# A change to a kernel

A Trainium2 kernel in raw Bass. Each change is traced through the code before it is run; then its result is given, and at the end why.

## The inputs

From the reference program:

~~~python
D_MODEL = 1024
BATCH = 1
SEQ = 512
DEPTH = 2
DEC_BATCH = 8
DEC_SEQ = 1
PAST_LEN = 1024
PAGE_SIZE = 128
N_HEADS = 16
QK_NOPE = 64
QK_ROPE = 32
V_HEAD = 64
Q_LORA = 384
KV_LORA = 256
ROPE_THETA = 10000.0
ATTN_SCALE = (QK_NOPE + QK_ROPE) ** -0.5
Q_BLOCK = 128
POOL_WINDOWS = (2, 4, 8, 16)
N_POOL_GROUPS = len(POOL_WINDOWS)
POOL_GROUP_WIDTH = D_MODEL // N_POOL_GROUPS
POOL_CTX = max(POOL_WINDOWS) - 1
N_EXPERTS = 16
N_EXPERT_GROUPS = 4
EXPERTS_PER_GROUP = N_EXPERTS // N_EXPERT_GROUPS
TOP_K = 2
D_EXPERT = 512
N_MIXERS = 2
N_MLA_LAYERS = (DEPTH + 1) // 2
N_POOL_LAYERS = DEPTH // 2
ALPHA = (2 * DEPTH) ** 0.25
BETA = (8 * DEPTH) ** -0.25
LN_EPS = 1e-5
RMS_EPS = 1e-6
kernel_name = 'mla_pool_hybrid_shared_router_moe_deepnorm_step'
~~~

The reference program's inputs, by name, type and shape:

~~~text
x_prompt: float32 [1, 512, 1024]
x_sample: float32 [8, 1, 1024]
cache_ckv: float32 [1, 80, 128, 256]
cache_krope: float32 [1, 80, 128, 32]
state_pool: float32 [1, 8, 15, 1024]
page_table: int32 [8, 8]
w_dq: float32 [1, 1024, 384]
g_q: float32 [1, 384]
w_uq: float32 [1, 384, 1536]
w_dkv: float32 [1, 1024, 288]
g_kv: float32 [1, 256]
w_uk: float32 [1, 256, 16, 64]
w_uv: float32 [1, 256, 16, 64]
w_o: float32 [1, 1024, 1024]
w_pool: float32 [1, 4, 256, 256]
pool_scale: float32 [1, 1024]
w_router: float32 [1024, 16]
router_bias: float32 [16]
w_gate: float32 [2, 16, 1024, 512]
w_up: float32 [2, 16, 1024, 512]
w_down: float32 [2, 16, 512, 1024]
ln1_g: float32 [2, 1024]
ln1_b: float32 [2, 1024]
ln2_g: float32 [2, 1024]
ln2_b: float32 [2, 1024]
~~~

## The kernel

This version passes the check below. Parts that the changes do not touch are left out, as marked.

~~~python
from contextlib import ExitStack
import numpy as np
import concourse.bass as bass
from concourse import mybir
D = 1024
SEQ = 512
DB = 8
TOK = SEQ + DB
P = 128
NT = SEQ // P + 1
KD = D // P
H, NOPE, ROPE, VH = 16, 64, 32, 64
PAIRS = H // 2
QL, KVL = 384, 256
MQ, MKV = QL // P, KVL // P
# ... lines 16 to 21 stand in the diff
WINDOWS = (2, 4, 8, 16)
ALPHA = 4.0 ** 0.25
SCALE = HQ ** -0.5
LN_EPS, RMS_EPS = 1e-5, 1e-6
BIG = 1e30
HALF = TOK // 2
# ... lines 28 to 36 left out
AXX = mybir.AxisListType.X
def rows_of(i):
    return P if i < NT - 1 else DB
def constants():
    parts, place, at = [], {}, 0
    def put(name, a, *dims):
        nonlocal at
        full = np.zeros((P, int(np.prod(a.shape[1:]))), np.float32)
        full[:a.shape[0]] = a.reshape(a.shape[0], -1)
        parts.append(full)
        place[name] = (at, dims or a.shape[1:])
        at += full.shape[1]
# ... lines 49 to 62 left out
    def natural(t):
        out = np.zeros((P, NT, half), np.float32)
        for j in range(NT):
            out[:rows_of(j), j] = t[P * j:P * j + rows_of(j)]
        return out
# ... lines 68 to 74 stand in the diff
    for g, w in enumerate(WINDOWS):
        for c in range(BAND):
            for r in range(max(0, c - w + 1), min(P, c + 1)):
                band[r, 0, g, c] = 1.0 / min(c + 1, w)
# ... lines 79 to 95 left out
    put("real_row", (i < DB).astype(np.float32)[:, None])
    put("no_row", (i >= DB).astype(np.float32)[:, None])
    put("over_k", rowwise(np.arange(NOV)))
    put("even_k", rowwise(np.arange(0, NOV, 2)))
# ... lines 100 to 105 stand in the diff
    with ctx:
        def sem(name):
            return ctx.enter_context(nc.semaphore(name))
        def sb(name, shape, dt=F32):
            return ctx.enter_context(nc.sbuf_tensor(name, shape, dt))
# ... lines 111 to 117 stand in the diff
        arena = sb("arena", [P, 15152])
        PS = ctx.enter_context(nc.psum_tensor("PS", [P, 4096], F32))
        def view(buf, off, *dims):
            n = int(np.prod(dims))
            ap = buf[:, off:off + n]
            if len(dims) == 2:
                return ap.rearrange("p (a b) -> p a b", a=dims[0])
            if len(dims) == 3:
                return ap.rearrange("p (a b c) -> p a b c", a=dims[0], b=dims[1])
            return ap
        def const(name):
            off, dims = place[name]
# ... lines 130 to 133 left out
        def bank(b, *dims, off=0):
            return view(PS, 512 * b + off, *(dims or (512,)))
        ident, ones, before = const("ident"), const("ones"), const("before")
        rope_q, cos_k, sin_k = const("rope_q"), const("cos_k"), const("sin_k")
        causal, own_sample = const("causal"), const("own_sample")
        band, band_s, own_s = const("band"), const("band_s"), const("own_s")
        slot0, slot_over, steps = const("slot0"), const("slot_over"), const("steps")
        before_e, earlier, prefer = const("before_e"), const("earlier"), const("prefer")
# ... lines 142 to 147 left out
        R0, R1 = ring
# ... lines 149 to 161 left out
        probT = view(R1, 2048, 2, 512)
        wqn = view(R1, 6936, MQ, 2 * HQ)
        wuq = view(R1, 7512, MQ, 256)
        wuk = view(R1, 8280, MKV, P)
# ... lines 166 to 185 stand in the diff
        qr = view(arena, 14936, DB, H)
        xe = [view(arena, 768 * s, CAP // 32, D // 4) for s in range(2)]
        xeT = [view(arena, 2048 + 768 * s, KD, CAP) for s in range(2)]
        sg = [view(arena, 3584 + 384 * s, KF, CAP) for s in range(2)]
# ... lines 190 to 224 left out
        rsum = view(small, 44, 8)
        rinv = view(small, 52, 8)
        s_mneg, s_sum, s_inv = view(small, 60, 1), view(small, 61, 1), view(small, 62, 1)
        bn = view(small, 66, NT, 12)
# ... lines 229 to 236 stand in the diff
        ZSTEP = -(-(TILES + 2) // (PAIRS - 2))
        xs = nc.dram_tensor("expert_rows", (ZSTEP * (PAIRS - 2) * CAP, D), F32).ap()
        yd = nc.dram_tensor("expert_out", (TILES * CAP, D), F32).ap()
        c_ld, wdq_ld, wdkv_ld, gain_ld, wuv_ld, router_ld, wo_ld = (
            sem(n) for n in ("c_ld", "wdq_ld", "wdkv_ld", "gain_ld", "wuv_ld", "router_ld", "wo_ld"))
        x_ld = [sem(f"x_ld{i}") for i in range(NT)]
# ... lines 243 to 249 stand in the diff
        latent_st = sem("latent_st")
        passed = sem("passed")
        pool_out = sem("pool_out")
        xt_ps = sem("xt_ps")
        xt_ev = [sem("xt_ev_dve"), sem("xt_ev_act")]
        cq_ps, cq_copied, cq_squared, cq_sum, rq_std, cq_done = (
            sem(n) for n in ("cq_ps", "cq_copied", "cq_squared", "cq_sum", "rq_std", "cq_done"))
        kraw_zero, kv_ps, kv_ss, kv_std, kv_ready, kr_ready, ck_ps, ck_ev = (
            sem(n) for n in ("kraw_zero", "kv_ps", "kv_ss", "kv_std", "kv_ready", "kr_ready",
                             "ck_ps", "ck_ev"))
        dve_step = sem("dve_step")
        wq_even, wq_odd, q_ps, q_ev, for_act, act_ev = (
            sem(n) for n in ("wq_even", "wq_odd", "q_ps", "q_ev", "for_act", "act_ev"))
        s_ps, min_set, exp_set, t_ps, o_ps, rinv_set, o_ev = (
            sem(n) for n in ("s_ps", "min_set", "exp_set", "t_ps", "o_ps", "rinv_set", "o_ev"))
        pt_ev = [sem("pt_ev_dve"), sem("pt_ev_act")]
        ql_ps, qb_set, tp_ps, sc_ps, new_masked, smin_set, sexp_set, sinv_set = (
            sem(n) for n in ("ql_ps", "qb_set", "tp_ps", "sc_ps", "new_masked", "smin_set",
                             "sexp_set", "sinv_set"))
        tp_ev = [sem("tp_ev_dve"), sem("tp_ev_act")]
        spT_ps, spT_ev, pv_ps, onat_set, ol_ps, ol_ev, uv_ps, uv_ev = (
            sem(n) for n in ("spT_ps", "spT_ev", "pv_ps", "onat_set", "ol_ps", "ol_ev", "uv_ps", "uv_ev"))
        mix_ps = sem("mix_ps")
        ln_z, ln_out = ([sem(f"{n}_{L}") for L in range(2)] for n in ("ln_z", "ln_out"))
        ln_agg, ln_std, ln_rstd, ln_nrm, ln_gam = (sem(n) for n in ("ln_agg", "ln_std", "ln_rstd", "ln_nrm", "ln_gam"))
        turn_ps, turn_ev = sem("turn_ps"), sem("turn_ev")
        lg_zero, lg_ps, lg_exp, sel_set, cnt_ps, idx_set, tab_set, scat, xscaled = (
            sem(n) for n in ("lg_zero", "lg_ps", "lg_exp", "sel_set", "cnt_ps", "idx_set", "tab_set",
                             "scat", "xscaled"))
        gath = [sem(f"gath{s}") for s in range(3)]
        diag_set, sum_ps, last_gath3, last_gath4 = (sem(n) for n in ("diag_set", "sum_ps", "last_gath3", "last_gath4"))
        last_gath, last_rows = gath + [last_gath3, last_gath4], (96, 96, 64, 32, 32)
        def expert_sems(L):
            two = ("wg_ld", "wu_ld", "wd_ld", "xe_ld", "y_st", "gate_ps", "up_ps", "down_ps")
            one = ("xeT_set", "sg_set", "h_set", "yT_set", "back_ps", "y_set")
            return {n: [sem(f"{n}{s}_{L}") for s in range(2)] for n in two} | {n: sem(f"{n}_{L}") for n in one}
        S = [expert_sems(0), expert_sems(1)]
# ... lines 287 to 290 left out
        page_bank = [4, 5, 3]
# ... lines 292 to 295 left out
        def hold(eng, s, value):
            eng.wait_ge(s, value)
            if not isinstance(value, int):
                eng.sem_inc(passed, 1)
        @block.sync
        def _(sp):
            sp.dma_start(C[:, 0:P], t["consts"][:, 0:P]).then_inc(x_ld[0], 16)
            for i in range(4):
# ... lines 304 to 310 stand in the diff
            sp.dma_start(gkv, bcast(t["g_kv"][0])).then_inc(gain_ld, 16)
            sp.dma_start(page_ids[0:1, :], t["page_table"].rearrange("b n -> (b n)").unsqueeze(0)).then_inc(pt_ld, 16)
            def load_pair(j):
                sp.dma_start(wqn, t["w_uq"][0].rearrange("(m p) n -> p m n", p=P)[:, :, bass.ds(2 * HQ * j, 2 * HQ)]
# ... lines 315 to 319 left out
            sp.dma_start(wr[:, :, :], t["w_router"].rearrange("(k p) n -> p k n", p=P)).then_inc(router_ld, 16)
# ... lines 321 to 328 left out
            for i in range(4):
                sp.dma_start(t["o_ckv_p"][0, 0, P * i:P * (i + 1), :], ckv[:, i, :]).then_inc(latent_st, 16)
                sp.dma_start(t["o_kr_p"][0, 0, P * i:P * (i + 1), :], krot[:, i, :]).then_inc(latent_st, 16)
            sp.dma_start(t["o_ckv_s"][0, :, 0, :], ckv[0:DB, 4, :]).then_inc(latent_st, 16)
            sp.dma_start(t["o_kr_s"][0, :, 0, :], krot[0:DB, 4, :]).then_inc(latent_st, 16)
            sp.dma_start(t["o_pool_s"][0, :, 0:CTX - 1, :], t["state_pool"][0, :, 1:CTX, :]).then_inc(out_st, 16)
# ... lines 335 to 348 stand in the diff
                sp.wait_ge(wq_odd, j)
                sp.wait_ge(for_act, 4 * j - 2)
                load_pair(j)
                sp.dma_start(xs[bass.ds(ZSTEP * CAP * (j - 2), ZSTEP * CAP), :].rearrange("(a p) d -> p a d", p=CAP),
# ... lines 353 to 364 stand in the diff
                    sp.wait_ge(*gate_free)
                sp.dma_start(wg[s], t["w_gate"][L, bass.ds(e, 1), :, :].rearrange("a (p k) f -> p (a k) f", p=P)
                             ).then_inc(q["wg_ld"][s], 16)
                if up_free:
                    sp.wait_ge(*up_free)
                sp.dma_start(wu[s], t["w_up"][L, bass.ds(e, 1), :, :].rearrange("a (p k) f -> p (a k) f", p=P)
                             ).then_inc(q["wu_ld"][s], 16)
                if down_free:
                    sp.wait_ge(*down_free)
                sp.dma_start(wd[s], t["w_down"][L, bass.ds(e, 1), :, :].rearrange("a (k p) d -> p (a k) d", p=P)
                             ).then_inc(q["wd_ld"][s], 16)
# ... lines 376 to 382 stand in the diff
                    sp.wait_ge(S[0]["xe_ld"][1], 64 * (nh + 1))
                    sp.dma_start(pscale, bcast(t["pool_scale"][0])).then_inc(st_ld, 16)
                    sp.dma_start(state[0:DB * CTX, :], t["state_pool"][0].rearrange("b c d -> (b c) d")).then_inc(st_ld, 16)
                    for slot, rows in ((0, 64), (1, 64), (2, 32)):
                        sp.wait_ge(gath[slot], rows)
# ... lines 388 to 406 left out
        def _(pe):
# ... lines 408 to 511 left out
            def attend(p, odd, par, meanwhile):
                def turned(i):
# ... lines 514 to 570 left out
            def latent_q():
                pe.wait_ge(ln_z[0], 4)
                for j in range(PAIRS):
                    for c in range(MKV):
                        for at in (0, 64):
# ... lines 576 to 643 stand in the diff
                            last = nc.tensor.matmul(bank(3, PAIRS, DB, 2, off=256)[at:at + 64, j, :, :],
                                                    wuv[:, c, P * j + at:P * j + at + 64], olat[:, c, :, 2 * j:2 * j + 2],
                                                    start=(c == 0), stop=(c == MKV - 1))
# ... lines 647 to 698 left out
            def router(L, i):
# ... lines 700 to 703 left out
                pe.wait_ge(turn_ev, turns[0])
                if i == 0:
                    pe.wait_ge(lg_zero, L + 1)
# ... lines 707 to 713 stand in the diff
            def counts(L):
                pe.wait_ge(sel_set, L + 1)
                nc.tensor.matmul(bank(6, NT * E, off=128), before, r_sel, start=True, stop=True)
                last = nc.tensor.matmul(bank(6, NT * E, off=208), ones, r_sel, start=True, stop=True)
                last.then_inc(cnt_ps, 1)
            def experts(L):
# ... lines 720 to 767 left out
                nh = pe.value_load(n_half[0:1, 0:1], min_val=E // 2, max_val=TILES // 2)
                with pe.Fori(0, nh) as u:
                    for s in range(2):
                        tile(u, s)
# ... lines 772 to 787 stand in the diff
            mix(0, 4)
            router(0, 4)
            counts(0)
# ... lines 791 to 830 left out
        def _(pool_e):
# ... lines 832 to 844 left out
            with pool_e.Fori(1, PAIRS) as j:
                hold(pool_e, wqn_ld, 16 * (j + 1))
                hold(pool_e, q_ps, 4 * j - 2)
# ... lines 848 to 861 stand in the diff
                    hold(pool_e, gb_ld[L][1], 32)
# ... lines 863 to 875 stand in the diff
                q = S[L]
                hold(pool_e, idx_set, 2 * (L + 1))
                hold(pool_e, zero_st, 16 * (PAIRS - 1))
                hold(pool_e, ln_out[L], NT)
                for i in range(NT):
                    for idx in (idx_a, idx_b):
                        pool_e.indirect_dma_start(
                            xs[:, :], bass.IndirectOffsetOnAxis(ap=idx[0:rows_of(i), i:i + 1], axis=0),
                            X[0:rows_of(i), i, :], None).then_inc(scat, 16)
                hold(pool_e, scat, 160 * (L + 1))
                if L == 0:
                    hold(pool_e, q["xeT_set"], 1)
                    pool_e.dma_start(gb[:, 0, :], bcast(t["ln1_g"][1])).then_inc(gb_ld[1][0], 16)
                    pool_e.dma_start(gb[:, 1, :], bcast(t["ln1_b"][1])).then_inc(gb_ld[1][0], 16)
# ... lines 890 to 893 left out
                def gather(i):
# ... lines 895 to 897 left out
                    for idx, y in ((idx_a, ya), (idx_b, yb)):
                        pool_e.indirect_dma_start(y[s][0:n, :], None, yd[:, :],
                                                  bass.IndirectOffsetOnAxis(ap=idx[0:n, i:i + 1], axis=0)).then_inc(gath[s], 16)
# ... lines 901 to 925 left out
        def _(act):
# ... lines 927 to 931 left out
            for n in range(2 * MQ):
                act.wait_ge(cq_copied, n + 1)
                part = (slice(None), n // 2, slice(HALF * (n % 2), HALF * (n % 2 + 1)))
                nc.scalar.activation(sq[part], cq[part], ACT.Square).then_inc(cq_squared, 1)
            act.wait_ge(c_ld, 16)
            for i in range(NT):
# ... lines 938 to 945 left out
                if i == 0:
                    for hf in range(2):
                        act.wait_ge(cq_sum, hf + 1)
                        nc.scalar.activation(rq[:, HALF * hf:HALF * (hf + 1)], bank(hf, HALF), ACT.Sqrt, scale=1.0 / QL,
                                             bias=rms_eps).then_inc(rq_std, 1)
# ... lines 951 to 963 left out
            def exps(p, par):
                for i in (3, 2, 1, 0):
                    act.wait_ge(min_set, 8 * p + 4 * par + scored(i))
                    c = 4 * par + i
                    nc.scalar.activation(prob[:, i, 0:P * (i + 1)], score(i), ACT.Exp, scale=-1.0,
                                         bias=mneg[:, c:c + 1], accum_out=rsum[:, c:c + 1]).then_inc(exp_set, 1)
            def take_probs(p, par, i):
                act.wait_ge(t_ps, 8 * p + 4 * par + 4 - i)
                nc.scalar.activation(probT[:, 1, 0:P * (i + 1)], bank(6, P * (i + 1)), ACT.Copy).then_inc(pt_ev[1], 1)
            def take_heads(p, n):
                act.wait_ge(for_act, n)
                nc.scalar.activation(oT[:, bass.ds(p, 1), 0:SEQ], bank(7, 1, SEQ), ACT.Copy).then_inc(act_ev, 1)
# ... lines 976 to 1000 left out
            def take_turn(dst, src_dims, cols=None):
                n = turns[0]
                turns[0] += 1
                act.wait_ge(turn_ps, n + 1)
                src = bank(turn_bank[n % 3], *src_dims)
                nc.scalar.activation(dst, src if cols is None else src[:, :, 0:cols], ACT.Copy).then_inc(turn_ev, 1)
            def deviation(L, which, k, i=None):
# ... lines 1008 to 1010 left out
                nc.scalar.activation(std[0:n, i:i + 1], mv[0:n, i, 1:2], ACT.Sqrt, bias=ln_eps[0:n, :]).then_inc(ln_std, 1)
            def normalise(L, i):
                n = rows_of(i)
                deviation(L, 1, i)
                act.wait_ge(ln_rstd, i + 1)
                nc.scalar.activation(X[0:n, i, :], X[0:n, i, :], ACT.Identity, scale=rstd[0:n, i:i + 1],
# ... lines 1017 to 1023 stand in the diff
                    for c in range(4):
                        act.dma_start(xe[s][32 * c:32 * (c + 1), :, :],
                                         xs[first, 256 * c:256 * (c + 1)].rearrange("(a j) d -> j a d", j=32)
                                         ).then_inc(q["xe_ld"][s], 16)
                act.wait_ge(lg_ps, L + 1)
                nc.scalar.activation(r_exp, bank(6, NT * E), ACT.Exp, scale=-1.0).then_inc(lg_exp, 1)
                act.wait_ge(tab_set, 2 * L + 2)
                nh = act.value_load(n_half[0:1, 0:1], min_val=E // 2, max_val=TILES // 2)
                act.sem_inc(q["y_set"], 1)
                for s in range(2):
                    act.sem_inc(q["y_st"][s], 16)
# ... lines 1035 to 1037 left out
                for i in range(NT):
                    n = rows_of(i)
                    nc.scalar.activation(X[0:n, i, :], X[0:n, i, :], ACT.Copy, scale=ALPHA).then_inc(xscaled, 1)
                def store(tl, s, count):
                    act.wait_ge(q["back_ps"], tl + 2)
                    act.wait_ge(q["y_st"][s], count)
                    nc.scalar.activation(ys[s][0:CAP, 0:512], bank(4)[0:CAP, :], ACT.Copy).then_inc(q["y_set"], 1)
                    act.wait_ge(q["y_set"], 2 * tl + 4)
                    act.dma_start(yd[bass.ds(CAP * tl, CAP), :], ys[s][0:CAP, :]).then_inc(q["y_st"][s], 16)
                def tile(u, s, more):
# ... lines 1048 to 1055 left out
                    nc.scalar.activation(yT[:, 0:4, :], bank(4, 4, CAP), ACT.Copy).then_inc(q["yT_set"], 1)
                tile(0, 0, False)
                tile(0, 1, True)
                with act.Fori(1, nh) as u:
# ... lines 1060 to 1091 stand in the diff
            deviation(0, 0, 4)
            take_rows(0, 4)
            experts(0)
            for step in range(2 * NT + 1):
# ... lines 1096 to 1114 left out
        def _(dve):
            chain = [0]
            def link(ins):
                chain[0] += 1
                ins.then_inc(dve_step, 1)
                dve.wait_ge(dve_step, chain[0])
            def mark(ins):
                chain[0] += 1
                ins.then_inc(dve_step, 1)
# ... lines 1124 to 1130 left out
            for i in range(NT):
                dve.wait_ge(xt_ps, 2 * i + 1)
                v.tensor_copy(XT[:, 0:4, P * i:P * i + rows_of(i)], bank((2 * i) % 4, 4, P)[:, :, 0:rows_of(i)]).then_inc(xt_ev[0], 1)
# ... lines 1134 to 1138 left out
            for i in range(NT):
# ... lines 1140 to 1147 left out
                if i >= 1 and i <= MQ:
                    m = i - 1
                    ins = v.scalar_tensor_tensor(out=cq[:, m, :], in0=cq[:, m, :], scalar=gq[:, m:m + 1], in1=rq,
# ... lines 1151 to 1166 left out
            v.tensor_copy(kT[1][0:64, :], ckT[0:64, 2, 0:SEQ]).then_inc(kr_ready, 1)
            def take_q(j, parity, hf, n):
# ... lines 1169 to 1172 left out
                ins = v.tensor_tensor(qT[parity][:, HALF * hf:HALF * (hf + 1)], ps, tab, ALU.mult)
                if hf:
# ... lines 1175 to 1178 left out
                    ins = v.tensor_tensor(qr[hi, :, bass.ds(2 * j + parity, 1)], ps[hi, c].unsqueeze(2),
                                          tab[hi, c].unsqueeze(2), ALU.mult)
                ins.then_inc(q_ev, 1)
# ... lines 1182 to 1192 left out
            def head_out(p, par):
                dve.wait_ge(exp_set, 8 * p + 4 * par + 4)
                v.reciprocal(rinv[:, 4 * par:4 * par + 4], rsum[:, 4 * par:4 * par + 4]).then_inc(rinv_set, 1)
                dve.wait_ge(rinv_set, 2 * p + par + 1)
                dve.wait_ge(o_ps, 2 * p + par + 1)
                v.tensor_tensor(osb[:, :, VH * par:VH * (par + 1)], bank(3, 4, VH, off=256 * par),
                                rinv[:, 4 * par:4 * par + 4].unsqueeze(2).to_broadcast([P, 4, VH]), ALU.mult).then_inc(o_ev, 1)
# ... lines 1200 to 1206 left out
                    head_out(p, par)
            for par in range(2):
                for hf in range(2):
                    take_q(0, par, hf, 2 * par + hf + 1)
# ... lines 1211 to 1260 stand in the diff
                    ins = v.tensor_copy(oT[part, :, SEQ:TOK].unsqueeze(3), bank(3, PAIRS, DB, 2, off=256)[part, :, :, e:e + 1])
                ins.then_inc(uv_ev, 1)
            def stats(L, which, i):
# ... lines 1264 to 1266 left out
                if which == 0:
                    dve.wait_ge(mix_ps, NT * L + i + 1)
                    if i < NT - 1:
                        v.scalar_tensor_tensor(out=x, in0=x, scalar=ALPHA, in1=view(PS, 1024 * (i % 2), D)[0:n, :],
                                               op0=ALU.mult, op1=ALU.add).then_inc(ln_z[L], 1)
                    else:
                        for g in range(4):
                            part = X[0:n, i, 256 * g:256 * (g + 1)]
                            ins = v.scalar_tensor_tensor(out=part, in0=part, scalar=ALPHA,
                                                         in1=bank(0, 256)[32 * g:32 * g + n, :], op0=ALU.mult, op1=ALU.add)
                        ins.then_inc(ln_z[L], 1)
                else:
# ... lines 1279 to 1283 left out
                    v.scalar_tensor_tensor(out=x, in0=yb[s][0:n, :], scalar=cb[0:n, i:i + 1], in1=x,
                                           op0=ALU.mult, op1=ALU.add).then_inc(ln_z[L], 1)
                dve.wait_ge(ln_z[L], k)
                for c in range(2):
                    ins = v.bn_stats(bn[0:n, i, 6 * c:6 * c + 6], X[0:n, i, 512 * c:512 * (c + 1)])
# ... lines 1289 to 1466 left out
            for i in range(NT - 1):
                v.tensor_scalar(diag[:, i, 0, :], ident, ca[:, i:i + 1], None, ALU.mult)
                ins = v.tensor_scalar(diag[:, i, 1, :], ident, cb[:, i:i + 1], None, ALU.mult)
            ins.then_inc(diag_set, 1)
            experts(1)
            def last_norm(k, i, halves):
                n = rows_of(i)
                x = X[0:n, i, :]
                for c in range(2):
                    ins = v.bn_stats(bn[0:n, i, 6 * c:6 * c + 6], halves[c])
# ... lines 1477 to 1479 left out
                src = x if i == 4 else view(PS, 512 * sum_at[i], D)
# ... lines 1481 to 1503 left out
def kernel(**inputs):
# ... lines 1505 to 1507 left out
    consts, place = constants()
# ... lines 1509 to 1518 left out
~~~

## The check

Each version is built for the chip and then run in the instruction-level simulator with its race detector on. The run must end, and the outputs must be finite and agree with the reference within bounds. A version can fail by a data race, a semaphore race, a deadlock, NaN or inf, wrong values, a read of memory that it has not written, or a refusal by the build. The simulator fills memory that was never written with NaN and refuses most reads of bytes that still belong to an earlier tile.

## Change 1, to the kernel above

~~~diff
--- before.py
+++ after.py
@@ -16,6 +16,8 @@
 HQ = NOPE + ROPE
 PAGE, NPAGES, NPHYS = 128, 8, 80
 PAST = PAGE * NPAGES
+BATCHES = DB // 2
+LATE = P + 64
 E, GROUPS, EPG, F = 16, 4, 4, 512
 KF = F // P
 CTX = 15
@@ -68,7 +70,11 @@
     put("cos_k", natural(cos))
     put("sin_k", natural(sin))
     put("causal", np.concatenate([np.zeros((P, SEQ - P)), np.where(i[None, :] > i[:, None], BIG, 0.0)], 1))
-    put("own_sample", np.broadcast_to(np.where(np.eye(DB) > 0, 0.0, BIG)[None], (H, DB, DB)))
+    own = np.full((P, BATCHES, DB), BIG)
+    for u in range(BATCHES):
+        for ab in range(2):
+            own[32 * ab:32 * ab + 32, u, 2 * u + ab] = 0.0
+    put("own_sample", own)
     band = np.zeros((P, 2, 4, BAND), np.float32)
     band_s = np.zeros((DB * CTX, 4, DB), np.float32)
     own_s = np.zeros((DB, 4, DB), np.float32)
@@ -100,6 +106,8 @@
     put("expert", rowwise(e))
     put("ln_eps", np.full((P, 1), LN_EPS))
     put("rms_eps", np.full((P, 1), RMS_EPS))
+    put("fold4", (i[:, None] % 32 == i[None, :] % 32))
+    put("fold2", (i[:, None] % 64 == np.arange(64)[None, :]))
     return np.concatenate(parts, 1).astype(np.float32), place
 def build(nc, t, consts_shape, place):
     ctx = ExitStack()
@@ -111,7 +119,8 @@
         ring = [sb("ring0", [P, 12288]), sb("ring1", [P, 12288])]
         X = sb("X", [P, NT, D])
         gb = sb("gb", [P, 4, D])
-        C = sb("C", list(consts_shape))
+        held = consts_shape[1] - LATE
+        C = sb("C", [P, held])
         wr = sb("wr", [P, KD, E])
         small = sb("small", [P, 272])
         ids = sb("ids", [P, 128], I32)
@@ -166,20 +175,24 @@
         qT = [view(R1, 8536, TOK), view(R1, 9056, TOK)]
         kT = [view(R1, 9576, SEQ), view(R1, 10088, SEQ)]
         osb = view(R1, 10600, 4, P)
-        ckp = [view(R1, at, NPAGES, KVL) for at in (3072, 0, 6144)]
-        krp = [view(R1, at, NPAGES, 4, ROPE) for at in (5120, 2048, 8192)]
-        kpT = view(R1, 9216, 3, PAST)
+        ckp = [[view(R1, 4096 * slot + 2048 * ab, NPAGES, KVL) for ab in range(2)] for slot in range(3)]
+        krp = view(R0, 10240, DB, 2, P)
         zero_src = view(R1, 11264, D)
         oT = view(arena, 0, PAIRS, TOK)
         ckv = view(arena, 4160, NT, KVL)
         ckT = view(arena, 5440, 3, TOK)
         XT = view(arena, 7168, KD, TOK)
-        xr = [[view(R0, 8192 + 1024 * s, KD, P) for s in range(2)], [view(arena, 7168 + 1024 * s, KD, P) for s in range(2)]]
+        xr = [[view(R1, 8192 + 1024 * (i % 2), KD, P) for i in range(NT - 1)] + [view(R0, 8192, KD, P)],
+              [view(arena, 7168 + 1024 * (i % 2), KD, P) for i in range(NT)]]
         wukT = view(arena, 7168, PAIRS, KVL)
         qlat = view(arena, 9216, MKV, DB, H)
         olat = view(arena, 9472, MKV, DB, H)
-        ps_s = view(arena, 9728, PAST + DB)
-        psT_s = view(arena, 10760, NPAGES + 1, H)
+        kpT = [[view(arena, 7168 + 1024 * c, PAST) for c in range(MKV)], [view(R0, 8192 + 1024 * c, PAST) for c in range(MKV)]]
+        krT = [view(C, place["rope_q"][0] + 256 * ab, 2, P) for ab in range(2)]
+        ps_s = view(arena, 9728, 512 + DB)
+        psT_s = view(arena, 10248, 4, P)
+        psT_new = view(arena, 10760, P)
+        qb = [view(arena, 10888 + 192 * a, 3, 2, 32) for a in range(2)]
         wuv = view(arena, 11328, MKV, D)
         cq = view(arena, 13376, MQ, TOK)
         qs = view(arena, 7000, PAIRS, 16)
@@ -229,8 +242,10 @@
         mv = view(small, 126, NT, 2)
         std, rstd, nmr = view(small, 136, NT), view(small, 141, NT), view(small, 146, NT)
         ca, cb = view(small, 152, NT), view(small, 158, NT)
-        qb = [view(arena, 10904 + 48 * s, 3, H) for s in range(3)]
         onat = view(arena, 13376, KVL)
+        qz = view(arena, 13632, DB, 4, 32)
+        fold4, fold2 = view(arena, 14656, P), view(arena, 14656 + P, 64)
+        s_min, s_other, s_total = view(small, 63, 1), view(small, 64, 1), view(small, 65, 1)
         page_ids = ids[:, 0:64]
         idx_a, idx_b = ids[:, 64:69], ids[:, 72:77]
         tile_ids, n_half = ids[:, 80:112], ids[:, 120:121]
@@ -243,7 +258,7 @@
         pt_ld, wqn_ld, wuk_ld, zero_set, zero_st = (
             sem(n) for n in ("pt_ld", "wqn_ld", "wuk_ld", "zero_set", "zero_st"))
         page_ld = [sem(f"page_ld{s}") for s in range(3)]
-        kr_ld, kr_dup = sem("kr_ld"), sem("kr_dup")
+        kr_ld, fold_ld = sem("kr_ld"), sem("fold_ld")
         gb_ld = [[sem(f"gb{w + 1}_ld_{L}") for w in range(2)] for L in range(2)]
         wp_ld, st_ld, wp_ready = sem("wp_ld"), sem("st_ld"), sem("wp_ready")
         out_st = sem("out_st")
@@ -304,7 +319,7 @@
                 sp.dma_start(X[:, i, :], t["x_prompt"][0, P * i:P * (i + 1), :]).then_inc(x_ld[i], 16)
             sp.dma_start(X[0:DB, 4, :], t["x_sample"][:, 0, :]).then_inc(x_ld[4], 16)
             sp.dma_start(wdq, t["w_dq"][0].rearrange("(k p) n -> p k n", p=P)).then_inc(wdq_ld, 16)
-            sp.dma_start(C[:, P:], t["consts"][:, P:]).then_inc(c_ld, 16)
+            sp.dma_start(C[:, P:], t["consts"][:, P:held]).then_inc(c_ld, 16)
             with nc.allow_non_contiguous_dma(reason="384 words"):
                 sp.dma_start(gq, t["g_q"][0].rearrange("(m p) -> p m", p=P)).then_inc(gain_ld, 16)
             sp.dma_start(wdkv, t["w_dkv"][0].rearrange("(k p) n -> p k n", p=P)).then_inc(wdkv_ld, 16)
@@ -335,14 +350,15 @@
             sp.wait_ge(wq_odd, 1)
             sp.wait_ge(for_act, 3)
             load_pair(1)
-            def load_pages(b, s):
-                for n in range(NPAGES):
-                    page = sp.value_load(page_ids[0:1, bass.ds(b * NPAGES + n, 1)], min_val=0, max_val=NPHYS - 1)
-                    sp.dma_start(ckp[s][:, n, :], t["cache_ckv"][0, bass.ds(page, 1), :, :].rearrange("a p d -> (a p) d")
-                                 ).then_inc(page_ld[s], 16)
+            def load_pages(u):
+                for ab in range(2):
+                    for n in range(NPAGES):
+                        at = (2 * u + ab) * NPAGES + n
+                        page = sp.value_load(page_ids[0:1, at:at + 1], min_val=0, max_val=NPHYS - 1)
+                        sp.dma_start(ckp[u % 3][ab][:, n, :],
+                                     t["cache_ckv"][0, bass.ds(page, 1), :, :].rearrange("a p d -> (a p) d")
+                                     ).then_inc(page_ld[u % 3], 16)
             sp.wait_ge(pt_ld, 16)
-            sp.wait_ge(cq_sum, 2)
-            load_pages(0, 0)
             sp.wait_ge(zero_set, 1)
             zeros = zero_src[0:CAP, :].unsqueeze(1)
             with sp.Fori(2, PAIRS) as j:
@@ -353,12 +369,15 @@
                              zeros.to_broadcast([CAP, ZSTEP, D])).then_inc(zero_st, 16)
             sp.dma_start(yd[E * CAP:, :].rearrange("(a p) d -> p a d", p=CAP), zeros.to_broadcast([CAP, NOV, D])
                          ).then_inc(zero_st, 16)
-            with sp.Fori(0, (DB - 2) // 3) as u:
-                for d in (1, 2, 3):
-                    sp.wait_ge(pv_ps, 3 * u + d)
-                    load_pages(3 * u + d, d % 3)
-            sp.wait_ge(pv_ps, DB - 1)
-            load_pages(DB - 1, 1)
+            sp.wait_ge(pv_ps, 1)
+            load_pages(0)
+            sp.dma_start(view(arena, 14656, LATE), t["consts"][:, held:]).then_inc(fold_ld, 16)
+            load_pages(1)
+            sp.wait_ge(zero_st, 16 * (PAIRS - 1))
+            sp.wait_ge(sc_ps, 1)
+            load_pages(2)
+            sp.wait_ge(pv_ps, 2)
+            load_pages(3)
             def load_expert(L, e, s, gate_free=None, up_free=None, down_free=None):
                 q = S[L]
                 if gate_free:
@@ -376,7 +395,7 @@
             for L in range(2):
                 q = S[L]
                 if L == 0:
-                    load_expert(0, 0, 1, gate_free=(pv_ps, DB + 2))
+                    load_expert(0, 0, 1, gate_free=(pv_ps, BATCHES + 1))
                     load_expert(0, 1, 0, gate_free=(mix_ps, NT), down_free=(lg_ps, 1))
                 else:
                     sp.wait_ge(S[0]["xeT_set"], 2 * nh + 1)
@@ -576,68 +595,78 @@
                             last = nc.tensor.matmul(bank(3, MKV, PAIRS, 16)[at:at + 64, c, j, :],
                                                     wukT[:, j, P * c + at:P * c + at + 64], qs[:, j, :], start=True, stop=True)
                 last.then_inc(ql_ps, 1)
-            def turn_pages(b, s, use):
-                pe.wait_ge(page_ld[s], 16 * NPAGES * use)
-                n = 0
+            def fold_rope():
+                pe.wait_ge(fold_ld, 16)
+                nc.tensor.matmul(bank(2, P), fold4, qr.rearrange("p b h -> p (b h)"), start=True, stop=True
+                                 ).then_inc(ql_ps, 1)
+            def turn_pages(u):
+                pe.wait_ge(page_ld[u % 3], 32 * NPAGES * (u // 3 + 1))
+                for n in range(10):
+                    N = 10 * u + n
+                    if n == 8:
+                        pe.wait_ge(kr_ld, 16 * NPAGES * DB)
+                    if N >= 3:
+                        pe.wait_ge(tp_ev[(N - 3) % 2], (N - 3) // 2 + 1)
+                    elif N == 2:
+                        pe.wait_ge(qb_set, 1)
+                    for a in range(4 if n < 8 else 2):
+                        if n < 8:
+                            ab, c, hf = n // 4, n // 2 % 2, n % 2
+                            src = ckp[u % 3][ab][:, 4 * hf + a, P * c:P * (c + 1)]
+                        else:
+                            src = krp[:, 2 * u + n - 8, a, :]
+                        last = nc.tensor.transpose(bank(page_bank[N % 3], 4, P)[:, a, :], src, ident)
+                    last.then_inc(tp_ps, 1)
+            def score_pages(u):
+                pe.wait_ge(tp_ev[0], 5 * u + 5)
+                pe.wait_ge(tp_ev[1], 5 * u + 5)
+                pe.wait_ge(qb_set, u + 1)
+                for c in range(MKV):
+                    for g in range(4):
+                        nc.tensor.matmul(bank(0)[32 * g:32 * g + 32, :], qb[u % 2][:, c, g % 2, :],
+                                         kpT[g % 2][c][:, 512 * (g // 2):512 * (g // 2 + 1)], start=(c == 0), stop=False)
+                for a in range(4):
+                    for g in range(4):
+                        nc.tensor.matmul(bank(0, 4, P)[32 * g:32 * g + 32, a, :], qz[:, 2 * u + g % 2, a, :],
+                                         krT[g % 2][:, g // 2, :], start=False, stop=(a == 3))
                 for c in range(3):
-                    if c == MKV:
-                        pe.wait_ge(kr_dup, b + 1)
-                    for hf in range(2):
-                        if n >= 3:
-                            pe.wait_ge(tp_ev[(n - 3) % 2], 3 * b + (n - 3) // 2 + 1)
-                        elif n == 2 and isinstance(b, int) and b == 0:
-                            pe.wait_ge(qb_set, 1)
-                        for a in range(4):
-                            pg = 4 * hf + a
-                            src = (ckp[s][:, pg, P * c:P * (c + 1)] if c < MKV
-                                   else krp[s][:, pg, :, :].rearrange("p a b -> p (a b)"))
-                            last = nc.tensor.transpose(bank(page_bank[n % 3], 4, P)[:, a, :], src, ident)
-                        last.then_inc(tp_ps, 1)
-                        n += 1
-            def turn_latent_out(b):
-                hold(pe, onat_set, b + 1)
+                    for g in range(4):
+                        last = nc.tensor.matmul(bank(1, DB)[32 * g:32 * g + 32, :], qb[u % 2][:, c, g % 2, :], ckT[:, c, SEQ:TOK],
+                                                start=(c == 0), stop=(c == 2))
+                last.then_inc(sc_ps, 1)
+            def weigh_pages(u):
+                pe.wait_ge(spT_ev, u + 1)
+                if u:
+                    pe.wait_ge(ol_ev, u)
+                for a in range(4):
+                    for g in range(4):
+                        last = nc.tensor.matmul(bank(7, KVL)[32 * g:32 * g + 32, :], psT_s[:, a, 32 * g:32 * g + 32],
+                                                ckp[u % 3][g % 2][:, 4 * (g // 2) + a, :], start=(a == 0), stop=(a == 3 and g >= 2))
+                for g in range(2):
+                    last = nc.tensor.matmul(bank(7, KVL)[32 * g:32 * g + 32, :], psT_new[0:DB, 32 * g:32 * g + 32], ckv[0:DB, 4, :],
+                                            start=False, stop=True)
+                last.then_inc(pv_ps, 1)
+            def turn_latent_out(u):
+                pe.wait_ge(onat_set, u + 1)
                 for c in range(MKV):
-                    last = nc.tensor.transpose(bank(7, MKV, H, off=256)[:, c, :], onat[0:H, P * c:P * (c + 1)], ident[0:H, 0:H])
+                    last = nc.tensor.matmul(bank(7, MKV, 64, off=256)[:, c, :], onat[:, P * c:P * (c + 1)], fold2, start=True, stop=True)
                 last.then_inc(ol_ps, 1)
-            def sample(b, s, before, after_one, following):
-                pe.wait_ge(tp_ev[0], 3 * b + 3)
-                pe.wait_ge(tp_ev[1], 3 * b + 3)
-                pe.wait_ge(qb_set, b + 1)
-                for hf in range(2):
-                    for c in range(3):
-                        nc.tensor.matmul(bank(hf)[0:H, :], qb[s][:, c, :], kpT[:, c, 512 * hf:512 * (hf + 1)],
-                                         start=(c == 0), stop=(c == 2))
-                for c in range(3):
-                    last = nc.tensor.matmul(bank(2, DB)[0:H, :], qb[s][:, c, :], ckT[:, c, SEQ:TOK], start=(c == 0), stop=(c == 2))
-                last.then_inc(sc_ps, 1)
-                if after_one:
-                    weigh_pages(b - 1, before)
-                if following:
-                    turn_pages(*following)
-                if after_one:
-                    turn_latent_out(b - 1)
-                hold(pe, sexp_set, b + 1)
-                turned = bank(6, NPAGES + 1, H, off=256)
-                for n in range(NPAGES):
-                    nc.tensor.transpose(turned[:, n, :], ps_s[0:H, P * n:P * (n + 1)], ident[0:H, 0:H])
-                nc.tensor.transpose(turned[0:DB, NPAGES, :], ps_s[0:H, PAST:PAST + DB], ident[0:H, 0:H]).then_inc(spT_ps, 1)
-                if after_one:
-                    pe.wait_ge(ol_ev, b)
-            def weigh_pages(b, s):
-                pe.wait_ge(spT_ev, b + 1)
-                for n in range(NPAGES):
-                    nc.tensor.matmul(bank(7, KVL)[0:H, :], psT_s[:, n, :], ckp[s][:, n, :], start=(n == 0), stop=False)
-                nc.tensor.matmul(bank(7, KVL)[0:H, :], psT_s[0:DB, NPAGES, :], ckv[0:DB, 4, :], start=False, stop=True
-                                 ).then_inc(pv_ps, 1)
             def samples():
-                sample(0, 0, None, False, (1, 1, 1))
-                with pe.Fori(0, (DB - 2) // 3) as u:
-                    for d in (1, 2, 3):
-                        sample(3 * u + d, d % 3, (d - 1) % 3, True, (3 * u + d + 1, (d + 1) % 3, u + 1 + (d + 1) // 3))
-                sample(DB - 1, 1, 0, True, None)
-                weigh_pages(DB - 1, 1)
-                turn_latent_out(DB - 1)
-                pe.wait_ge(ol_ev, DB)
+                for u in range(BATCHES):
+                    score_pages(u)
+                    if u:
+                        weigh_pages(u - 1)
+                    if u < BATCHES - 1:
+                        turn_pages(u + 1)
+                    if u:
+                        turn_latent_out(u - 1)
+                    pe.wait_ge(sexp_set, u + 1)
+                    for a in range(4):
+                        nc.tensor.transpose(bank(2, 4, P)[:, a, :], ps_s[:, P * a:P * (a + 1)], ident)
+                    nc.tensor.transpose(bank(6, P, off=256)[0:DB, :], ps_s[:, 512:512 + DB], ident).then_inc(spT_ps, 1)
+                weigh_pages(BATCHES - 1)
+                turn_latent_out(BATCHES - 1)
+                pe.wait_ge(ol_ev, BATCHES)
                 for j in range(PAIRS):
                     for c in range(MKV):
                         for at in (0, 64):
@@ -707,7 +736,7 @@
                 for k in range(KD):
                     for at in range(0, n, 64):
                         m = min(64, n - at)
-                        last = nc.tensor.matmul(bank(6, NT, E)[at:at + m, i, :], xr[L][i % 2][:, k, at:at + m], wr[:, k, :],
+                        last = nc.tensor.matmul(bank(6, NT, E)[at:at + m, i, :], xr[L][i][:, k, at:at + m], wr[:, k, :],
                                                 start=(k == 0), stop=(k == KD - 1))
                 if i == NT - 1:
                     last.then_inc(lg_ps, 1)
@@ -772,16 +801,15 @@
                 turn_back(2 * nh)
             pe.wait_ge(wo_ld, 16)
             pe.wait_ge(act_ev, 4 * PAIRS)
-            pe.sem_inc(pv_ps, 2)
+            pe.sem_inc(pv_ps, 1)
             pe.wait_ge(router_ld, 32)
             mix(0, 0)
             for i in range(1, 4):
                 mix(0, i)
                 router(0, i - 1)
             latent_q()
-            turn_pages(0, 0, 1)
-            pe.wait_ge(tp_ev[0], 3)
-            pe.wait_ge(tp_ev[1], 3)
+            fold_rope()
+            turn_pages(0)
             router(0, 3)
             samples()
             pe.wait_ge(uv_ev, 1)
@@ -848,14 +876,6 @@
                 copy_even()
                 hold(pool_e, q_ps, 4 * j)
                 copy_odd()
-            def load_keys(b, s):
-                for n in range(NPAGES):
-                    page = pool_e.value_load(page_ids[0:1, bass.ds(b * NPAGES + n, 1)], min_val=0, max_val=NPHYS - 1)
-                    pool_e.dma_start(krp[s][:, n, 0, :], t["cache_krope"][0, bass.ds(page, 1), :, :].rearrange("a p d -> (a p) d")
-                                     ).then_inc(kr_ld, 16)
-                hold(pool_e, kr_ld, 16 * NPAGES * (b + 1))
-                nc.gpsimd.tensor_copy(krp[s][:, :, 1:4, :], krp[s][:, :, 0:1, :].to_broadcast([P, NPAGES, 3, ROPE])
-                                      ).then_inc(kr_dup, 1)
             def shift(L, i):
                 n = rows_of(i)
                 if i == 0:
@@ -863,13 +883,10 @@
                 hold(pool_e, ln_gam, i + 1)
                 nc.gpsimd.tensor_tensor(X[0:n, i, :], X[0:n, i, :], gb[0:n, 3, :], ALU.add).then_inc(ln_out[L], 1)
             hold(pool_e, pt_ld, 16)
-            load_keys(0, 0)
-            with pool_e.Fori(0, (DB - 2) // 3) as u:
-                for d in (1, 2, 3):
-                    hold(pool_e, pv_ps, 3 * u + d)
-                    load_keys(3 * u + d, d % 3)
-            hold(pool_e, pv_ps, DB - 1)
-            load_keys(DB - 1, 1)
+            for at in range(DB * NPAGES):
+                page = pool_e.value_load(page_ids[0:1, at:at + 1], min_val=0, max_val=NPHYS - 1)
+                pool_e.dma_start(krp[:, at // NPAGES, at // 4 % 2, ROPE * (at % 4):ROPE * (at % 4 + 1)],
+                                 t["cache_krope"][0, bass.ds(page, 1), :, :].rearrange("a p d -> (a p) d")).then_inc(kr_ld, 16)
             hold(pool_e, uv_ps, 1)
             pool_e.dma_start(wpool, t["w_pool"][0].rearrange("g (k p) d -> p (g k) d", p=P)).then_inc(wp_ld, 16)
             for L in range(2):
@@ -1017,7 +1034,7 @@
                                      bias=nmr[0:n, i:i + 1]).then_inc(ln_nrm, 1)
             def take_rows(L, i):
                 for g in range(2):
-                    take_turn(xr[L][i % 2][:, 4 * g:4 * g + 4, 0:rows_of(i)], (4, P), rows_of(i))
+                    take_turn(xr[L][i][:, 4 * g:4 * g + 4, 0:rows_of(i)], (4, P), rows_of(i))
             def experts(L):
                 q = S[L]
                 def load_rows(s, first):
@@ -1060,32 +1077,33 @@
                     tile(u, 0, True)
                     tile(u, 1, True)
                 store(2 * nh - 1, 1, 16 * nh)
-            def take_pages(b):
-                for n in (1, 3, 5):
-                    act.wait_ge(tp_ps, 6 * b + n + 1)
-                    nc.scalar.activation(kpT[:, n // 2, 512:1024], bank(page_bank[n % 3]), ACT.Copy).then_inc(tp_ev[1], 1)
-            def take_latent_out(b):
-                act.wait_ge(ol_ps, b + 1)
-                nc.scalar.activation(olat[:, :, bass.ds(b, 1), :], bank(7, MKV, 1, H, off=256), ACT.Copy).then_inc(ol_ev, 1)
-            def sample(b, after_one, more):
-                act.wait_ge(smin_set, b + 1)
-                nc.scalar.activation(ps_s[0:H, :], view(PS, 0, PAST + DB)[0:H, :], ACT.Exp, scale=-1.0,
-                                     bias=s_mneg[0:H, :], accum_out=s_sum[0:H, :]).then_inc(sexp_set, 1)
-                if more:
-                    take_pages(b + 1)
-                if after_one:
-                    take_latent_out(b - 1)
+            def take_pages(u):
+                for n in range(1, 10, 2):
+                    act.wait_ge(tp_ps, 10 * u + n + 1)
+                    if n < 8:
+                        ab, c, hf = n // 4, n // 2 % 2, n % 2
+                        ins = nc.scalar.activation(kpT[ab][c][:, 512 * hf:512 * (hf + 1)], bank(page_bank[(10 * u + n) % 3]), ACT.Copy)
+                    else:
+                        ins = nc.scalar.activation(krT[n - 8], bank(page_bank[(10 * u + n) % 3], 2, P), ACT.Copy)
+                    ins.then_inc(tp_ev[1], 1)
+            def take_latent_out(u):
+                act.wait_ge(ol_ps, u + 1)
+                nc.scalar.activation(olat[:, :, 2 * u:2 * u + 2, :], bank(7, MKV, 2, 32, off=256)[:, :, :, 0:H], ACT.Copy
+                                     ).then_inc(ol_ev, 1)
             def samples():
-                sample(0, False, True)
-                with act.Fori(1, DB - 1) as b:
-                    sample(b, True, True)
-                sample(DB - 1, True, False)
-                take_latent_out(DB - 1)
+                for u in range(BATCHES):
+                    act.wait_ge(smin_set, u + 1)
+                    nc.scalar.activation(ps_s, view(PS, 0, 512 + DB), ACT.Exp, scale=-1.0, bias=s_mneg, accum_out=s_sum
+                                         ).then_inc(sexp_set, 1)
+                    if u < BATCHES - 1:
+                        take_pages(u + 1)
+                    if u:
+                        take_latent_out(u - 1)
+                take_latent_out(BATCHES - 1)
             deviation(0, 0, 0)
             for i in range(1, 4):
                 take_rows(0, i - 1)
                 deviation(0, 0, i)
-            act.wait_ge(zero_st, 16 * (PAIRS - 1))
             take_pages(0)
             take_rows(0, 3)
             samples()
@@ -1211,50 +1229,63 @@
             with dve.Fori(0, PAIRS - 1) as p:
                 pair(p, True)
             pair(PAIRS - 1, False)
-            def set_qb(b, s):
-                v.tensor_copy(qb[s][:, 0:MKV, :].unsqueeze(2), qlat[:, :, bass.ds(b, 1), :])
-                v.tensor_copy(qb[s][:, MKV:MKV + 1, :], qr[:, bass.ds(b, 1), :]).then_inc(qb_set, 1)
-            def take_pages(b):
-                for n in (0, 2, 4):
-                    dve.wait_ge(tp_ps, 6 * b + n + 1)
-                    v.tensor_copy(kpT[:, n // 2, 0:512], bank(page_bank[n % 3])).then_inc(tp_ev[0], 1)
-            def latent_out(b):
-                dve.wait_ge(pv_ps, b + 3)
-                v.tensor_scalar(onat[0:H, :], bank(7, KVL)[0:H, :], s_inv[0:H, :], None, ALU.mult).then_inc(onat_set, 1)
-            def sample(b, after_one, more_in):
-                if more_in is not None:
-                    set_qb(b + 1, more_in)
-                dve.wait_ge(sc_ps, b + 1)
-                v.tensor_tensor(bank(2, 1, DB)[0:H, :, :], bank(2, 1, DB)[0:H, :, :], own_sample[0:H, bass.ds(b, 1), :], ALU.add
-                                ).then_inc(new_masked, 1)
-                dve.wait_ge(new_masked, b + 1)
-                v.tensor_reduce(s_mneg[0:H, :], view(PS, 0, PAST + DB)[0:H, :], AXX, ALU.min).then_inc(smin_set, 1)
-                if after_one:
-                    latent_out(b - 1)
-                if more_in is not None:
-                    take_pages(b + 1)
-                dve.wait_ge(spT_ps, b + 1)
-                turned = bank(6, NPAGES + 1, H, off=256)
-                v.tensor_copy(psT_s[:, 0:NPAGES, :], turned[:, 0:NPAGES, :])
-                v.tensor_copy(psT_s[0:DB, NPAGES, :], turned[0:DB, NPAGES, :]).then_inc(spT_ev, 1)
-                dve.wait_ge(sexp_set, b + 1)
-                v.reciprocal(s_inv[0:H, :], s_sum[0:H, :]).then_inc(sinv_set, 1)
-                dve.wait_ge(sinv_set, b + 1)
+            def set_qb(u):
+                v.tensor_copy(qb[u % 2][:, 0:MKV, :, 0:H], qlat[:, :, 2 * u:2 * u + 2, :])
+                v.tensor_copy(qb[u % 2][:, MKV, :, 0:H], qr[:, 2 * u:2 * u + 2, :]).then_inc(qb_set, 1)
+            def take_pages(u):
+                for n in range(0, 10, 2):
+                    dve.wait_ge(tp_ps, 10 * u + n + 1)
+                    if n < 8:
+                        ab, c, hf = n // 4, n // 2 % 2, n % 2
+                        ins = v.tensor_copy(kpT[ab][c][:, 512 * hf:512 * (hf + 1)], bank(page_bank[(10 * u + n) % 3]))
+                    else:
+                        ins = v.tensor_copy(krT[n - 8], bank(page_bank[(10 * u + n) % 3], 2, P))
+                    ins.then_inc(tp_ev[0], 1)
+            def latent_out(u):
+                dve.wait_ge(pv_ps, u + 2)
+                v.tensor_scalar(onat, bank(7, KVL), s_inv, None, ALU.mult).then_inc(onat_set, 1)
+            def sample_pair(u):
+                first, second = slice(0, 64), slice(64, P)
+                if u < BATCHES - 1:
+                    set_qb(u + 1)
+                dve.wait_ge(sc_ps, u + 1)
+                link(v.tensor_tensor(bank(1, DB), bank(1, DB), own_sample[:, u, :], ALU.add))
+                link(v.tensor_reduce(s_min, view(PS, 0, 512 + DB), AXX, ALU.min))
+                link(v.tensor_copy(s_other[first, :], s_min[second, :]))
+                link(v.tensor_tensor(s_mneg[first, :], s_min[first, :], s_other[first, :], ALU.min))
+                v.tensor_copy(s_mneg[second, :], s_mneg[first, :]).then_inc(smin_set, 1)
+                if u:
+                    latent_out(u - 1)
+                if u < BATCHES - 1:
+                    take_pages(u + 1)
+                dve.wait_ge(spT_ps, u + 1)
+                v.tensor_copy(psT_s, bank(2, 4, P))
+                v.tensor_copy(psT_new[0:DB, :], bank(6, P, off=256)[0:DB, :]).then_inc(spT_ev, 1)
+                dve.wait_ge(sexp_set, u + 1)
+                link(v.tensor_copy(s_other[first, :], s_sum[second, :]))
+                link(v.tensor_tensor(s_total[first, :], s_sum[first, :], s_other[first, :], ALU.add))
+                if u:
+                    dve.wait_ge(onat_set, u)
+                link(v.reciprocal(s_inv[first, :], s_total[first, :]))
+                link(v.tensor_copy(s_inv[second, :], s_inv[first, :]))
             def samples():
+                v.memset(qz, 0.0)
+                v.memset(qb[0], 0.0)
+                link(v.memset(qb[1], 0.0))
                 dve.wait_ge(ql_ps, 1)
                 for c in range(MKV):
                     ins = v.tensor_copy(qlat[:, c, :, :].rearrange("p b (j e) -> p j e b", e=2),
                                         bank(3, MKV, PAIRS, 16)[:, c, :, :].rearrange("p j (e b) -> p j e b", e=2))
                 link(ins)
-                set_qb(0, 0)
-                dve.wait_ge(zero_st, 16 * (PAIRS - 1))
+                dve.wait_ge(ql_ps, 2)
+                for a in range(4):
+                    part = slice(32 * a, 32 * a + 32)
+                    v.tensor_copy(qz[part, :, a, 0:H], bank(2, DB, H)[part, :, :])
+                set_qb(0)
                 take_pages(0)
-                sample(0, False, 1)
-                with dve.Fori(0, (DB - 2) // 3) as u:
-                    for d in (1, 2, 3):
-                        sample(3 * u + d, True, (d + 1) % 3)
-                sample(DB - 1, True, None)
-                latent_out(DB - 1)
+                for u in range(BATCHES):
+                    sample_pair(u)
+                latent_out(BATCHES - 1)
                 dve.wait_ge(uv_ps, 1)
                 for e in range(2):
                     part = slice(64 * e, 64 * e + 64)
~~~

### Trace

**Step 1. Hunks in order.**
- Constants: `BATCHES=4`, `LATE=192`. `own_sample` becomes [P,4,8], and `fold4`, `fold2` go last.
- `C` shrinks to `held`, and its DMA is cut to match.
- Views: `ckp` fills R1 0..12288 in three 4096 slots, and `krp` is R0 10240..12288. `xr[0]` is R1 8192/9216 plus R0 8192. `kpT` is arena 7168 and R0 8192, and `krT` lies over `rope_q`. `ps_s` shrinks in place, `psT_s` and `qb` move, and `psT_new`, `qz` and the folds are new in the arena.
- Semaphores: `fold_ld` replaces `kr_dup`.
- sync: page loads go per pair of samples, with new waits on `pv_ps`, `sc_ps`, `zero_st`.
- PE: `fold_rope`, ten-group `turn_pages`, `score_pages`, `weigh_pages`, matmul `turn_latent_out`. The caller drops two `tp_ev` waits before `router(0, 3)`, and `pv_ps` gets 1, not 2.
- Pool: 64 key loads. ACT and DVE: matching evacuations in banks 0 to 7.

**Step 2. Constants.** Does the late block line up? `fold4` is 128 columns and `fold2` 64, put last, so `consts[:, held:]` is exactly 192 columns. It goes to `view(arena, 14656, LATE)`, ending at 14848, below `qr` at 14936. PE waits `fold_ld, 16`. Old `cq` ends at 14936, and the load follows `sp.wait_ge(pv_ps, 1)`, which PE raises after `act_ev, 4 * PAIRS`, so all reads of `cq` are over. Closed.

**Step 3. Arena sums.** `ps_s` 9728+520=10248; `psT_s` +512=10760; `psT_new` +128=10888; `qb` +384=11272, under `wuv` at 11328. `onat` is 13376..13632 and `qz` 13632..14656. `kpT[0]` 7168..9216 lies over `wukT`, which PE reads in `latent_q` before the transposes that `tp_ps` reports. PE matmuls complete in program order, so this holds.

**Step 4. R1 slots.** Loads 0 and 1 cover 0..8192 after all attention has been taken. Load 2 covers 8192..12288, which holds `xr[0][0..3]` and `zero_src`. It waits `zero_st` at 16*7 (six loop stores plus one) and `sc_ps, 1`, issued on PE after `router(0, 3)`. Load 3 reuses slot 0 after `pv_ps, 2`, which is 1 from the `sem_inc` plus `weigh_pages(0)`. `page_ld` is 16 DMAs x 16 = 256 = `32 * NPAGES`, and 512 on the second use. The last `pv_ps` is 5, equal to `BATCHES + 1`. Earlier contents of R0 10240..12288 are in lines left out.

**Step 5. Score arithmetic.** g%2 is the sample, g//2 the half of the pages. The c=0 matmul starts each quadrant of bank 0 over 512 columns, and the later rope matmuls with `start=False` add. `qz` is nonzero only on rows 32a..32a+31 for block a, and `krT` row 32a+r holds page 4*half+a, so columns 128a.. get the right page. `fold4` sums `qr` over partitions equal mod 32, which equals the old fourfold duplication. `own_sample` puts BIG on partitions 64 up, so the new token counts once. Padding rows are zeroed by the linked memsets and yield finite numbers. Values look right.

**Step 6. DVE chain.** The two-half minimum moves s_min[64:128] to partitions 0..63 by a one-input copy, then a `tensor_tensor` with both inputs starting at 0, each linked. The sum and reciprocal are linked too, and `s_inv` is rewritten only after `onat_set, u`. For u=0 no `latent_out` has run, and for u=3 the wait is 3, met by `latent_out(2)`. ACT overwrites `ps_s` for u+1 after `smin_set`, behind DVE's wait on `spT_ps` for u. Same-engine reads after writes are covered.

**Step 7. Banks 7, 2, 1.** `weigh_pages(u)` waits `ol_ev, u`, so ACT has emptied bank 7 at offset 256. `turn_latent_out` waits `onat_set`, so DVE has left columns 0..255. Bank 2: `fold_rope` follows `ln_z[0] >= 4`, which ends the mix read; the spT transposes wait `sexp_set`, behind DVE's copy of the folded q and of the previous turn. Last trip: `weigh_pages(3)` needs `ol_ev` 3, which ACT's iteration 3 supplies. No cycle appears.

**Step 8. The page banks at the boundary to the router.** `turn_pages(0)` has N=0..9 in banks 4,5,3,4,5,3,4,5,3,4. Group N waits only for N-3; N=9 waits `tp_ev[0]` at 4, that is group 6. When the function returns, groups 7 (bank 5, ACT), 8 (bank 3, DVE) and 9 (bank 4, ACT) may be unread. The old caller then had `pe.wait_ge(tp_ev[0], 3)` and `pe.wait_ge(tp_ev[1], 3)`. Those are deleted and `router(0, 3)` follows at once. What do the router's transposes write? `take_turn` reads `bank(turn_bank[n % 3], ...)`. The definition of `turn_bank` and router lines 700 to 703 are left out. The printed lines narrow it: mixes of layer 0 use banks 0..3, logits use 6, leaving 4, 5 and 7 for three turning banks. Turns for row block 3 are n=6 and 7, two different entries if the three are distinct, so at least one is bank 4 or 5.

**Step 9. Does another wait close it?** The turning waits shown are on `turn_ev`, raised by ACT in `take_rows`. Rows 0..2 were taken before `take_pages(0)` in ACT order, so their `turn_ev` counts say nothing of groups 7 and 9. `score_pages(0)` waits `tp_ev` at 5, but comes after the router. The old pair of waits was repeated by `sample(0)`, so its only evident purpose was to keep the router off these banks. PE can thus write a bank that ACT still has to read. The PSUM page of the Trainium skill says a TensorE write against a ScalarE read on one bank and quadrant is a collision, not arbitrated. This stays open and becomes the finding.

**Step 10. Remaining places.** `krT` over `rope_q` is written after the last `take_q`. `qb[(u+1)%2]` is rewritten after `sc_ps` for u, itself behind the scores of u-1. The expert load into ring 0 waits `mix_ps, NT`, after all samples, and its down part waits `lg_ps`, after `xr[0][4]` is read. These hold.

**Step 11. Weighing.** The arithmetic and the other handshakes hold. The one access left unordered is the router's transpose for row block 3 against ACT's reads of page groups 7 and 9 in banks 5 and 4. It rests on an inferred `turn_bank`, so some doubt remains. The forecast is a race on PSUM, met before any wrong value is compared.

Verdict before the run: it fails with a data race (chance of passing: 27 in 100).

### Result

The version failed with a data race.

~~~text
PsumBankConflict: PSUM bank conflict (core 0): PE WRITE(PS) and the earlier Activation READ(PS) both use PSUM bank 5, partitions 0-31, and nothing orders them: the earlier instruction is Activation instruction #183 and engine PE is only synchronized with Activation instructions through #182.
Prior Instruction I-5603 : ACT Activation wait:S[tp_ps]>=8 out=[dt.float32@ring0_set+9728:[[12288, 128], [1, 512]]] in=[dt.float32@PS_set+2560:[[4096, 128], [1, 512]], 0, 1, 0] func=ActivationFunctionType.Copy  update:S[tp_ev_act]++1
Current Instruction I-2315 :  PE Matmult wait:S[turn_ev]>=5 out=[dt.float32@PS_set+2560:[[4096, 128], [1, 128]]] in=[dt.float32@C_set:[[3684, 128], [1, 128]], dt.float32@X_set+3584:[[5120, 128], [1, 128]]] start_tensor_calc=True stop_tensor_calc=True is_transpose=True tile_size=(128, 128) tile_position=(0, 0) 
~~~

## Trying a fix

Steps 8 and 9 found it: ACT instruction #183, waiting `tp_ps` >= 8, reads group 7 from bank 5, while PE, at `turn_ev` >= 5, transposes row block 3 there. PE must wait for all five `tp_ev` counts per engine before `router(0, 3)`, which also covers groups 8 and 9.

~~~diff
--- before.py
+++ after.py
@@ -811,4 +811,6 @@
             fold_rope()
             turn_pages(0)
+            pe.wait_ge(tp_ev[0], 5)
+            pe.wait_ge(tp_ev[1], 5)
             router(0, 3)
             samples()
~~~

Ten groups give each `tp_ev` five increments, so both waits end only after every page bank is read. No cycle follows: PE has issued all ten groups, and ACT runs `take_pages(0)` before `take_rows(0, 3)`. Later boundaries are covered by the same counts in `score_pages`. The remaining risk is a second fault in later sample trips, in reused ring space or in values, none of which the failed run reached. Chance of passing: 82 in 100.

The patched version passed the check.

The run passed, so the boundary into `router(0, 3)` is closed in the simulator; the patched version was not run on a chip. It cures the fault. "PE must wait for all five `tp_ev` counts per engine" goes further than the message shows: group 7 needs only `tp_ev[1]` at 4. The fifth count of `tp_ev[1]` adds group 9 in bank 4, and `tp_ev[0], 5` adds group 8 in bank 3; whether the router needs either rests on `turn_bank`, which is left out. Ring reuse was partly reached in the failed run, which wrote ring0.

## Why change 1 failed

The Trainium skill's PSUM page gives the rule: a TensorE write and a ScalarE read of one bank and quadrant must be ordered. It says colliding readers mostly get wrong data with an error status, and an earlier write would replace the unread keys. A chip can be harmed whenever PE's write overlaps or precedes ACT's read (not run). Before the change, the two waits at 3 covered all six groups.

The trace in hindsight. Steps 8 and 9 decided it, and they hold. One reason in step 10 is false: `sample_pair(u)` calls `set_qb(u + 1)` before its `dve.wait_ge(sc_ps, u + 1)`, so the rewrite of `qb[(u+1)%2]` does not come after the scores of u. It is safe because `sample_pair(u - 1)` had already waited for `sc_ps` at u, which the scores of u-1 raise, so the step's conclusion stands. Step 8 inferred the turning banks by elimination, since `turn_bank` is left out; the message confirms one of them. Step 11's mention of group 9 in bank 4 is not confirmed by the run, though `tp_ev[1], 5` orders that group too. The doubts about the rest of the rewrite are settled only as far as the simulator goes: the patched version passed with nothing else altered.

To carry over. When a pipelined evacuation loop is rewritten, check the waits that stood after its call. The loop's inner waits leave its last three groups possibly unread here, and the next writer of those PSUM banks must be ordered after the read of each group whose bank it reuses. A final count, recounted for the new loop length, does this, and so does any other wait that implies it.
